# A change to a kernel

A Trainium2 kernel in Tile for eight cores. Each change is traced through the code before it is run; then its result is given, and at the end why.

## The inputs

From the reference program:

~~~python
D_MODEL = 1024
BATCH = 1
SEQ = 1024
DEPTH = 1
GDN_HEADS = 4
GDN_HEAD_DIM = 128
GDN_WIDTH = GDN_HEADS * GDN_HEAD_DIM
GDN_CONV = 4
GDN_CHUNK = 64
NSA_Q_HEADS = 8
NSA_KV_HEADS = 2
NSA_HEAD_DIM = 64
NSA_WIDTH = NSA_Q_HEADS * NSA_HEAD_DIM
NSA_KV_WIDTH = NSA_KV_HEADS * NSA_HEAD_DIM
NSA_CMP_LEN = 32
NSA_CMP_STRIDE = 16
NSA_CMP_HIDDEN = 256
NSA_SEL_LEN = 64
NSA_TOPN = 16
NSA_WINDOW = 512
NSA_QBLOCK = 64
NSA_FORCE_SCORE = 1e4
NEG_INF = -1e30
MIX_WIDTH = GDN_WIDTH + NSA_WIDTH
IN_SIZES = (GDN_WIDTH, GDN_WIDTH, GDN_WIDTH, GDN_WIDTH, GDN_HEADS, GDN_HEADS,
            NSA_WIDTH, NSA_KV_WIDTH, NSA_KV_WIDTH, NSA_KV_WIDTH, NSA_KV_WIDTH,
            NSA_KV_WIDTH, NSA_KV_WIDTH, 3 * NSA_Q_HEADS)
IN_WIDTH = 4 * GDN_WIDTH + 2 * GDN_HEADS + NSA_WIDTH + 6 * NSA_KV_WIDTH + 3 * NSA_Q_HEADS
D_FF = 2816
LN_EPS = 1e-5
RMS_EPS = 1e-6
L2_EPS = 1e-6
DN_ALPHA = (2 * DEPTH) ** 0.25
DN_BETA = (8 * DEPTH) ** -0.25
~~~

The reference program's inputs, by name, type and shape, before any split over the cores:

~~~text
x: bfloat16 [1, 1024, 1024]
ln1_g: bfloat16 [1, 1024]
ln1_b: bfloat16 [1, 1024]
ffn1_wg: bfloat16 [1, 1024, 2816]
ffn1_wu: bfloat16 [1, 1024, 2816]
ffn1_wd: bfloat16 [1, 2816, 1024]
w_in: bfloat16 [1, 1024, 3360]
gdn_conv_w: bfloat16 [1, 4, 1536]
gdn_a_log: bfloat16 [1, 4]
gdn_dt_bias: bfloat16 [1, 4]
gdn_norm_w: bfloat16 [1, 128]
nsa_cmp_pos_k: bfloat16 [1, 32, 64]
nsa_cmp_pos_v: bfloat16 [1, 32, 64]
nsa_cmp_k_w1: bfloat16 [1, 2048, 256]
nsa_cmp_k_w2: bfloat16 [1, 256, 64]
nsa_cmp_v_w1: bfloat16 [1, 2048, 256]
nsa_cmp_v_w2: bfloat16 [1, 256, 64]
w_out: bfloat16 [1, 1024, 1024]
ln2_g: bfloat16 [1, 1024]
ln2_b: bfloat16 [1, 1024]
ffn2_wg: bfloat16 [1, 1024, 2816]
ffn2_wu: bfloat16 [1, 1024, 2816]
ffn2_wd: bfloat16 [1, 2816, 1024]
ln3_g: bfloat16 [1, 1024]
ln3_b: bfloat16 [1, 1024]
~~~

## The kernel

This version passes the check below. Parts that the changes do not touch are left out, as marked.

~~~python
import random
import numpy as np
import concourse.bass as bass
from concourse import mybir
from concourse.libnrt import PhysicalAddress, get_dma_mask_from_physical, logical_to_physical_core_id
from concourse.kernels.custom_comms.operand import DstId, remote_transfer
BF = mybir.dt.bfloat16
F32 = mybir.dt.float32
ACT = mybir.ActivationFunctionType
ALU = mybir.AluOpType
AX = mybir.AxisListType
NEG = -1e30
# ... lines 13 to 19 left out
        "ffn1_wu": (None, None, "hbm"),
        "ffn1_wd": (None, "hbm", None),
        "ffn2_wg": (None, None, "hbm"),
        "ffn2_wu": (None, None, "hbm"),
        "ffn2_wd": (None, "hbm", None),
    }
def _consts():
    import ml_dtypes
    bf = ml_dtypes.bfloat16
    i = np.arange(128)
    ident = np.eye(128)
    trimask = np.where(i[None, :] <= i[:, None], 0.0, NEG)
    trimask_t = trimask.T
    wmask = np.where(i[None, :] > i[:, None], 0.0, NEG)
    lev = []
    for b in (1, 2, 4, 8, 16, 32, 64):
        r, c = i[:, None], i[None, :]
        m = (r // (2 * b) == c // (2 * b)) & ((r // b) % 2 == 1) & ((c // b) % 2 == 0)
        lev.append(-m.T.astype(np.float64))
    cb = np.concatenate([ident, trimask, trimask_t, wmask, wmask.T] + lev, axis=1).astype(bf)
# ... lines 40 to 53 stand in the diff
        for s in range(4):
            wrow[c, 0, s] = 0.0 if c - 4 + s >= 0 else NEG
        wrow[c, 1] = 1.0
    return cb, U, mc.astype(bf), mct.astype(bf), krow.reshape(8, 2, -1).astype(bf), wrow.reshape(8, 2, -1).astype(bf)
class _Tile:
    count = 0
    def __init__(self, alloc, shape, tag, bufs, psum=False, space=None, eager=False, loose=False, early=False):
        _Tile.count += 1
        self.alloc, self.shape, self.tag, self.bufs, self.psum, self.space, self.eager, self.loose, self.early = alloc, tuple(shape), tag, bufs, psum, space, eager, loose, early
        self.key, self.real, self.ops, self.slot = f"{tag} {_Tile.count}", None, [], 0
class _View:
    def __init__(self, tile, chain=()):
        self.tile, self.chain = tile, chain
    def _add(self, f, idx=None):
        return _View(self.tile, self.chain + ((f, idx),))
    def __getitem__(self, idx):
        return self._add(lambda a: a[idx], idx)
    def rearrange(self, *a, **k):
        return self._add(lambda v: v.rearrange(*a, **k))
    def unsqueeze(self, *a):
# ... lines 74 to 76 left out
    def region(self):
        t = self.tile
        n = int(np.prod(t.shape[1:]))
        if not t.psum and self.chain and self.chain[0][1] is not None:
            try:
                ids = np.arange(t.shape[0] * n).reshape(t.shape)[self.chain[0][1]]
# ... lines 83 to 87 left out
    def free(self):
        ids = np.zeros(self.tile.shape, dtype=np.int8)
# ... lines 90 to 97 left out
        return int(np.prod(ids.shape[1:]))
# ... lines 99 to 109 left out
class _Op:
    def __init__(self, eng, fn, dur, lat):
        self.eng, self.fn, self.dur, self.lat = eng, fn, dur, lat
        self.preds, self.succs, self.tiles, self.after, self.inst = {}, [], [], [], None
        self.start = self.end = None
class _Recorder:
# ... lines 116 to 119 left out
    def region(self, ap):
# ... lines 121 to 123 left out
        try:
# ... lines 125 to 130 left out
            for s, n in reversed(dims[1:]):
                if s:
                    r, pos, size = 0, 0, 1
                    while n:
                        if n & 1:
                            r |= m << (pos * s)
                            pos += size
# ... lines 138 to 144 left out
    def add(self, op, writes, reads):
        for ap, w in [(a, True) for a in writes] + [(a, False) for a in reads]:
# ... lines 147 to 150 left out
            if isinstance(ap, _View):
                if ap.tile not in op.tiles:
                    op.tiles.append(ap.tile)
# ... lines 154 to 160 left out
                    ap.tile.ops.append(op)
        for ap, w in [(a, True) for a in writes] + [(a, False) for a in reads]:
            key, p0, p1, m = self.region(ap)
            self.hist.setdefault(key, []).append((op, p0, p1, m, w))
        self.ops.append(op)
        return op
    def run(self, issue):
        ops = self.ops
        for i, o in enumerate(ops):
            o.idx = i
            for a in o.after:
                o.preds[a] = True
        lat = lambda p, o, true: (p.lat if true else 0.0) + (0.0 if p.eng == o.eng else 1.6 if o.eng == "DMA" else self.SYNC)
        for o in ops:
            for p in o.preds:
                p.succs.append(o)
        deg, topo = {o: len(o.preds) for o in ops}, [o for o in ops if not o.preds]
        for o in topo:
            for s in o.succs:
                deg[s] -= 1
                if not deg[s]:
                    topo.append(s)
# ... lines 183 to 185 left out
        for o in ops:
            for v in o.tiles:
                if v.ops[0] is o:
                    queue.setdefault(v.tag, []).append(v)
        def plan(prio):
# ... lines 191 to 193 left out
            def ready(o):
                o.ready = max((p.end + lat(p, o, tr) for p, tr in o.preds.items()), default=0.0)
                avail.setdefault(o.eng, []).append(o)
# ... lines 197 to 202 left out
            def slot(o):
                t = 0.0
                for v in o.tiles:
# ... lines 206 to 213 left out
                    when, v.slot = min((vacant(u, o), i) for i, u in enumerate(tags.setdefault(v.tag, [None] * v.bufs)))
# ... lines 215 to 221 left out
            while len(order) < len(ops):
# ... lines 223 to 247 left out
                order.append(o)
# ... lines 249 to 269 left out
        for o in order:
            o.inst = o.fn()
            for a in o.after:
                issue(o.inst, a.inst)
        self.on, self.ops, self.hist = False, [], {}
class _Engine:
    def __init__(self, rec, real, name):
        self._r, self._real, self._name = rec, real, name
    def __getattr__(self, meth):
        f = getattr(self._real, meth)
        rec, eng = self._r, self._name
        def call(*a, **k):
# ... lines 282 to 285 left out
            pos = [x for x in a if _is_ap(x)]
            if "out" not in k:
                outs, pos = outs + pos[:1], pos[1:]
            reads = pos + rest
# ... lines 290 to 292 left out
            n = o.free() if isinstance(o, _View) else int(np.prod([x for x in o.shape[1:]]))
            if meth == "tensor_reduce":
                i = k["in_"]
                n = i.free() if isinstance(i, _View) else int(np.prod(list(i.shape)[1:]))
# ... lines 297 to 312 left out
        return call
# ... lines 314 to 319 left out
def kernel(tc, ins, outs):
# ... lines 321 to 330 left out
    with tc.manual_schedule(engines={mybir.EngineType.SP, mybir.EngineType.PE, mybir.EngineType.DVE, mybir.EngineType.Activation}), tc.sbuf_pool(name="wreg", bufs=1) as wp, tc.sbuf_pool(name="sb", bufs=1) as sb, \
# ... lines 332 to 334 left out
        def place(pool, base, phase, shape, dt, name, bufs=1):
            o = cur.get(phase, base)
            n = int(np.prod(shape[1:])) * mybir.dt.size(dt)
# ... lines 338 to 354 left out
        def nbank(name="pn", shape=(128, 512), dt=F32):
            return bank(name, shape, dt, "pn")
# ... lines 357 to 362 left out
        nc.sync.dma_start(out=pre["ffn1", "wg", 0][:], in_=ins["ffn1_wg"][0, :, 0:256].rearrange("(k p) f -> p k f", p=128))
# ... lines 364 to 368 left out
        nc.sync.dma_start(out=xo[:, 0, :], in_=ins["x"][0, bass.ds(half * 128, 128), :])
        nc.sync.dma_start(out=xo[:, 1, :], in_=ins["x"][0, bass.ds(128 - half * 128, 128), :])
        cb = sb.tile([128, 12 * 128], BF, name="cb")
        nc.scalar.dma_start(out=cb[:, 0:128], in_=cb_d[:, 0:128])
        ident = cb[:, 0:128]
# ... lines 374 to 377 left out
        def load_ffn(L, behind=None, between=lambda n: None):
            wg, wu, off = [], [], 0
            for n, (a, b) in enumerate(FC):
                for lst, nm in ((wg, "wg"), (wu, "wu")):
                    o, off = off, off + 8 * (b - a) * 2
                    if (L, nm, n) in pre:
                        lst.append(pre[L, nm, n])
                        continue
                    t = wp.tile([128, 8, b - a], BF, name=f"{L}{nm}{n}", offset=o)
                    dma = nc.sync.dma_start(out=t[:], in_=ins[f"{L}_{nm}"][0, :, a:b].rearrange("(k p) f -> p k f", p=128))
                    if behind is not None and len(wu) == 0 and len(wg) == 0:
                        after(dma, behind)
                    lst.append(t)
            wd = []
            for n, (a, b) in enumerate(((0, 6), (6, 11))):
                t = wp.tile([128, b - a, 1024], BF, name=f"{L}wd{n}", offset=off)
                off += (b - a) * 2048
                nc.sync.dma_start(out=t[:], in_=ins[f"{L}_wd"][0, a * 128:b * 128, :].rearrange("(k p) f -> p k f", p=128))
                wd.append(t)
            between(3)
# ... lines 398 to 410 stand in the diff
        for t in (kall[64:128, :, 0], kwin[64:128]):
            nc.gpsimd.memset(t, 0.0)
# ... lines 413 to 418 stand in the diff
            dma = nc.sync.dma_start
            if n == 3:
                dma(out=cb[:, 128:], in_=cb_d[:, 128:])
                dma(out=U[:], in_=U_d[:, :])
# ... lines 423 to 432 stand in the diff
        R2 = 67584
        off = R2
        CH = [(2056, 2568), (2568, 3360), (1536, 2048), (512, 1024), (0, 512), (1024, 1536)]
        xown = lambda k: x1T[:, k, :]
        win = []
        for n, (a, b) in enumerate(CH):
            t = wp.tile([128, 8, b - a], BF, name=f"win{n}", offset=off)
            off += 8 * (b - a) * 2
            win.append(t)
            rec.spaces[t.name] = (off - 8 * (b - a) * 2, off)
        def load_win(n, k=0, m=8):
            a, b = CH[n]
            return nc.sync.dma_start(out=win[n][:, k:m], in_=ins["w_in"][0, 128 * k:128 * m, a:b].rearrange("(k p) f -> p k f", p=128))
        def wcol(k, a, n):
            for i, (lo, hi) in enumerate(CH):
                if lo <= a and a + n <= hi:
                    return win[i][:, k, a - lo:a - lo + n]
            raise AssertionError
        lnp = {}
        def load_ln(nm, behind=None):
            for s in ("g", "b"):
                t = sb.tile([128, 1024], BF, name=f"{nm}{s}", tag=f"ln{s}")
                dma = nc.sync.dma_start(out=t[:], in_=ins[f"{nm}_{s}"][0:1, :].partition_broadcast(128))
                if behind is not None:
                    after(dma, behind)
                lnp[nm, s] = t
        def after(dma, inst):
            if isinstance(dma, _Op):
                dma.after.append(inst)
                return
            tc.add_manual_dep(dma.ins, inst.ins.name, mybir.DependencyInfo(mybir.DependencyClass.Sync, mybir.DependencyReason.DATA), reason="load pacing")
        wba = sb.tile([128, 8, 8], BF, name="wba")
        nc.sync.dma_start(out=wba[:], in_=ins["w_in"][0, :, 2048:2056].rearrange("(k p) f -> p k f", p=128))
        def behind(inst, first):
            tc.add_manual_dep(inst.ins, first.ins.name, mybir.DependencyInfo(mybir.DependencyClass.NoSync, mybir.DependencyReason.SCHED_ONLY), reason="order")
        load_win(1, 0, 3)
        kown = sb.tile([128, 2, 2, 128], BF, name="kown")
        nc.gpsimd.memset(kown[64:128], 0.0)
        nc.gpsimd.memset(kown[64:66], 1.0)
        nc.gpsimd.memset(kown[64:65], 0.0)
# ... lines 473 to 498 stand in the diff
            open_ = {}
            def up(f0, lo, hi):
                nf = min(2, 11 - f0)
                if f0 not in open_:
                    open_[f0] = (bank("pg", (128, 2, 2, 128)), bank("pu", (128, 2, 2, 128)))
                for lst, ps in zip((wg, wu), open_[f0]):
                    for j in range(nf):
                        t, o = fslice(lst, f0 + j)
                        for i, k in enumerate((4, 0, 5, 1, 6, 7, 2, 3)):
                            nc.tensor.matmul(ps[:, j, lo:hi], lhsT=t[:, k, o:o + 128], rhs=aT(k, lo, hi), start=(i == 0), stop=(i == 7))
                if hi == 2:
                    pg, pu = open_.pop(f0)
                    sg = rot.tile([128, 2, 2, 128], BF, name="sg", tag="sg")
                    nc.scalar.activation(sg[:, :nf], pg[:, :nf], ACT.Silu)
                    nc.vector.tensor_tensor(out=hT[:, f0:f0 + nf].rearrange("p f (a b) -> p f a b", a=2), in0=pu[:, :nf], in1=sg[:, :nf], op=ALU.mult)
            for f0 in range(0, 2 * early, 2):
                up(f0, 0, 1)
            for f0 in range(0, 2 * early, 2):
                up(f0, 1, 2)
                hook(f0)
            for f0 in range(2 * early, 11, 2):
                up(f0, 0, 2)
                hook(f0)
            ym = []
            for h in (1, 0):
                for n, (a, b) in enumerate(((0, 512), (512, 1024)) if h else PIECES):
                    py = nbank("py", (128, b - a))
                    for f in range(11):
                        w = wd[0][:, f] if f < 6 else wd[1][:, f - 6]
                        nc.tensor.matmul(py[:], lhsT=hT[:, f, h * 128:(h + 1) * 128], rhs=w[:, a:b], start=(f == 0), stop=(f == 10))
                    if h == 1:
# ... lines 530 to 536 stand in the diff
        xT = ovt(1, [128, 2, 8, 128], BF, "xT")
        for h in range(2):
            pt = bank("pt", (128, 8, 128), BF)
            for k in range(8):
                nc.tensor.transpose(pt[:, k, :], xo[:, h, k * 128:(k + 1) * 128], ident)
            cp2 = nc.vector.tensor_copy if h == 0 else nc.scalar.copy
            cp2(out=xT[:, h], in_=pt[:])
        hT1 = ovt(1, [128, 11, 256], BF, "hT1")
        yo = ovt(1, [128, 1024], BF, "yo")
        yr = ovt(1, [128, 1024], BF, "yr")
        def p2p(dst, transfers_of):
            with tc.collective(replica_groups=G8, shared_outs=[dst], sems=1, alternate_barrier_sems=True) as cc:
                recv = cc.sems[0]
                for arm in tc.SwitchCoreId([mybir.EngineType.Pool], n=128):
                    me = arm.logical % 8
                    base = arm.logical - me
                    trs = []
                    for (r, s_ap, d_ap) in transfers_of(me):
                        pd = logical_to_physical_core_id(base + r, arm.node_id_4, trn_type="TRN2")
                        m = get_dma_mask_from_physical(arm.pa.phys, pd)
                        pa = PhysicalAddress.from_phys(pd)
                        trs.append(remote_transfer(dst_ids=[DstId(rid=pa.rid, pnc=pa.pnc)], dma_engine_mask=m, remote_sem=recv.sem, src=s_ap, dst=d_ap))
                    cc.remote_dma_fused(trs)
                cc.wait_inc(recv, 16, acquire=[dst])
        ea = sb.tile([128, 4], F32, name="ea")
        xa = ovt(1, [128, 1024], F32, "xa")
# ... lines 563 to 568 stand in the diff
                nc.scalar.activation(ea[:], ga[:, 0:4], ACT.Exp)
            if f0 == 0:
                nc.vector.tensor_scalar(out=xa[:], in0=xo[:, 0, :], scalar1=2.0 * ALPHA, scalar2=None, op0=ALU.mult)
            if f0 == 10:
                nc.gpsimd.tensor_scalar(out=nwh[:], in0=nw[:], scalar1=0.5, scalar2=None, op0=ALU.mult)
            if f0 == 2:
                pcw = nbank("pcw", (128, 12, 4), BF)
# ... lines 576 to 590 stand in the diff
            st = rot.tile([128, 4, 6], F32, name="bnst", tag="bnst")
            for n, (a, b) in enumerate(PIECES):
                if halves is not None:
                    halves(n, a, b)
                for c in range(a, b, 256):
                    nc.vector.bn_stats(out=st[:, c // 256, :], in_=y(c, c + 256))
            mv = rot.tile([128, 2], F32, name="mv", tag="mv")
            nc.vector.bn_aggr(out=mv[:], in_=st[:])
            rs = rot.tile([128, 2], F32, name="rs", tag="rs")
            nc.vector.tensor_scalar(out=rs[:, 0:1], in0=mv[:, 1:2], scalar1=eps_of[nm], scalar2=None, op0=ALU.add)
            nc.gpsimd.tensor_tensor(out=rs[:, 0:1], in0=rs[:, 0:1], in1=mhalf[:, 0:1], op=ALU.pow)
            nc.vector.scalar_tensor_tensor(out=rs[:, 1:2], in0=mv[:, 0:1], scalar=-1.0, in1=rs[:, 0:1], op0=ALU.mult, op1=ALU.mult)
            xh = rot.tile([128, 1024], BF, name="xh", tag="xh", bufs=1)
            for e, a, b, f in cut:
                if e == "A":
                    nc.scalar.activation(xh[:, a:b], y(a, b), ACT.Identity, scale=rs[:, 0:1], bias=rs[:, 1:2])
                else:
                    nc.vector.tensor_scalar(out=xh[:, a:b], in0=y(a, b), scalar1=mv[:, 0:1], scalar2=rs[:, 0:1], op0=ALU.subtract, op1=ALU.mult)
                for g in f:
                    g(xh)
            return xh
        def affine(xbf, xh, nm):
            nc.vector.tensor_tensor(out=xbf[:], in0=xh[:], in1=lnp[nm, "g"][:], op=ALU.mult)
            nc.vector.tensor_tensor(out=xbf[:], in0=xbf[:], in1=lnp[nm, "b"][:], op=ALU.add)
        def affine_T(dst, xh, i):
            pts = {}
            for k in (4, 5, 0, 1, 6, 7, 3, 2):
                j = k if k in (2, 3) else k // 2 + 8
                if j not in pts:
                    pts[j] = (bank if k < 3 else nbank)("pt", (128, 2, 128), BF)
                pts[k] = pts[j][:, k % 2, :]
                nc.tensor.transpose(pts[k], xh[:, k * 128:(k + 1) * 128], ident)
            for k in (4, 0, 5, 1, 6, 7, 2, 3):
                g, b = lnT[:, i, k:k + 1], lnT[:, i + 1, k:k + 1]
                if k < 3:
                    nc.scalar.activation(dst(k), pts[k], ACT.Identity, scale=g, bias=b)
                else:
# ... lines 628 to 637 stand in the diff
        halo = ovt(2, [128, 10, 56], BF, "halo")
        nc.vector.memset(halk[:, 0], 0.0)
        nc.vector.memset(halo[:, 0], 0.0)
        nc.vector.memset(halo[:, 9], 0.0)
        kc2 = ovt(2, [128, 2, 3, 144], BF, "kc2")
        nc.gpsimd.memset(kc2[:], 0.0)
        x1T = sb.tile([128, 8, 128], BF, name="x1T")
        affine_T(lambda k: x1T[:, k, :], xh, 0)
        def allgather(pairs, sems=1):
            if not rec.on:
                return gather_now(pairs, sems)
            kb = sum(int(np.prod(list(s.shape))) for _, s in pairs) * 2 / 1024
            op = _Op("POOL", lambda: gather_now(pairs, sems), 0.3, 1.2 + kb * 8 / 350)
            op.what = "allgather"
            return rec.add(op, [d for d, _ in pairs], [s for _, s in pairs])
        def gather_now(pairs, sems):
            dsts_srcs = [(_get(d), _get(s)) for d, s in pairs]
            with tc.collective(replica_groups=G8, shared_outs=[d for d, _ in dsts_srcs], sems=sems) as cc:
                if sems > 1:
                    n = [cc.remote_dma_broadcast_einops(d, s, remote_sem=cc.sems[i], repeat="R p f -> S p R f") for i, (d, s) in enumerate(dsts_srcs)]
                    return [cc.wait_inc(cc.sems[i], n[i], acquire=[d]) for i, (d, _) in enumerate(dsts_srcs)][0]
# ... lines 659 to 684 left out
        for i, (c, n) in enumerate(((2048, 8), (3336, 24))):
# ... lines 686 to 693 left out
        def load_w1(kd):
            return nc.sync.dma_start(out=w1[:, kd], in_=ins[f"nsa_cmp_{'kv'[kd]}_w1"][0, :, :].rearrange("(p r) h -> r p h", r=128))
        nc.scalar.activation(tiny[:], sp[:, 0:1], ACT.Tanh)
        project(0, tails[:, 0:4])
        got = nc.vector.tensor_copy(out=raw[:, 4:8, 0:3], in_=halk[:, bass.ds(pid_v, 1)].rearrange("p o k t -> p (o k) t"))
        after(load_win(0), got_k)
        after(load_w1(0), got_k)
        def project_nq():
            pq = nbank("pq", (128, 4, 128))
# ... lines 703 to 705 left out
            qv = qT[0:64].rearrange("p v (j h) t -> p (v j) h t", h=2)
            for h in range(2):
                nc.scalar.mul(out=qv[:, :, h, :], in_=pq[h * 64:(h + 1) * 64], mul=0.125)
        def project_kcvc():
            pc = nbank("pc", (128, 2, 128))
            for kd, c in enumerate((2568, 2696)):
                for k in range(8):
                    nc.tensor.matmul(pc[:, kd, :], lhsT=wcol(k, c, 128), rhs=xown(k), start=(k == 0), stop=(k == 7))
            nc.vector.tensor_copy(out=hso[:, 24:56].rearrange("p (a b) -> p a b", b=16), in_=pc[:, :, 0:16])
            nc.vector.tensor_copy(out=rkc[:, :, 0:128], in_=pc[:])
        def project_kv(half):
          if half == 0:
            pk = bank("pk", (128, 2, 128))
            for i, c in enumerate((2824, 3080)):
                for k in range(8):
                    nc.tensor.matmul(pk[:, i, :], lhsT=wcol(k, c, 128), rhs=xown(k), start=(k == 0), stop=(k == 7))
            for kv in range(2):
                nc.vector.tensor_copy(out=kown[0:64, :, kv, :], in_=pk[kv * 64:(kv + 1) * 64, :, :])
          else:
            pv = bank("pv", (128, 2, 2, 64))
            for i, c in enumerate((2952, 3208)):
# ... lines 727 to 751 left out
        for r, w in enumerate((U, ones_b)):
# ... lines 753 to 764 left out
        def project_z():
            pz = nbank("pz")
# ... lines 767 to 792 left out
        ib = ident.unsqueeze(1).broadcast_to([128, 4, 128])
# ... lines 794 to 808 left out
        def gdn():
# ... lines 810 to 812 left out
            def decay(a):
                pE = bank("pE", (128, 4, 128))
                for h in range(4):
                    for i in range(3):
                        nc.tensor.matmul(pE[:, h, :], lhsT=v3[:, i, 4 * a + h:4 * a + h + 1].broadcast_to([128, 128]), rhs=ident, start=(i == 0), stop=False)
                    nc.tensor.matmul(pE[:, h, :], lhsT=ident, rhs=trimT, start=False, stop=True)
# ... lines 819 to 823 left out
            after(load_w1(1), allgather([(halo[:, 1:9], hso[:])]))
# ... lines 825 to 829 left out
            for h in range(4):
                nc.tensor.matmul(pbc[:, h, :], lhsT=rkb[:, h:h + 1].broadcast_to([128, 128]), rhs=ident, start=True, stop=True)
# ... lines 832 to 845 left out
            for l in range(7):
# ... lines 847 to 851 left out
                nB.append(t)
# ... lines 853 to 855 left out
            for a in range(2):
                px = bank("px", (128, 2, 128), BF)
                for h in range(2):
                    nc.tensor.transpose(px[:, h, :], XT[a][:, h, :], ident)
                x = mk["X"][a]()
                cp[a](x[:], px[:])
                X.append(x)
# ... lines 863 to 868 left out
            kd_ = mid([128, 4, 128], BF, "kd")()
# ... lines 870 to 872 left out
            def natural(c0):
                pn = nbank("pn", (128, 4, 128), BF)
                for h in range(4):
                    nc.tensor.transpose(pn[:, h, :], cv[:, c0 + h, :], ident)
                return pn
            def side(l):
# ... lines 879 to 882 left out
                if l == 2:
                    decay(1)
                    pm = nbank("pm", (128, 4, 128))
# ... lines 886 to 896 left out
            for l in range(1, 7):
                Z = []
                for a in range(2):
                    pz_ = bank("pZ", (128, 2, 128))
                    if a:
                        nc.tensor.matmul(pz_[:], lhsT=ident, rhs=ib[:, 0:2], start=True, stop=True)
# ... lines 903 to 909 left out
                    Z.append(z)
                yield 1
                nX, nXT = [], []
                for a in range(2):
                    if l < 6:
# ... lines 915 to 919 left out
                        nX.append(x)
# ... lines 921 to 925 left out
                    nXT.append(xt)
# ... lines 927 to 948 left out
            for h in range(4):
                nc.tensor.matmul(pQ[:, h, :], lhsT=nW[:, h, :], rhs=PT[:, h, :], start=True, stop=False)
                nc.tensor.matmul(pQ[:, h, :], lhsT=qe[:, h, :], rhs=ident, start=False, stop=True)
# ... lines 952 to 955 left out
            for a in range(2):
                nc.vector.memset(Sall[a][:, 0], 0.0)
                got = nc.vector.tensor_copy(out=Sall[a][:, 1], in_=mball[a][:, 0, 1])
            keep["got"] = got
# ... lines 960 to 970 left out
                nc.tensor.matmul(pOg[:, h, :], lhsT=PT[:, h, :], rhs=Us[:, h, :], start=True, stop=False)
                nc.tensor.matmul(pOg[:, h, :], lhsT=QS[:, h, :], rhs=So[:, h, :], start=False, stop=True)
            rq = sb.tile([128, 4], F32, name="rq")
            nc.vector.tensor_scalar(out=rq[:], in0=rn[:, 0], scalar1=float(128.0 ** -0.5), scalar2=None, op0=ALU.mult)
            osq = turn([128, 4, 128], BF, "osq", "osq", bufs=1)
            oss = sb.tile([128, 4], F32, name="oss")
            for h in range(4):
                nc.scalar.activation(osq[:, h, :], pOg[:, h, :], ACT.Square, scale=rq[:, h:h + 1], accum_out=oss[:, h:h + 1])
            nc.vector.tensor_scalar(out=oss[:], in0=oss[:], scalar1=1.0 / 128, scalar2=1e-6, op0=ALU.mult, op1=ALU.add)
            orr = sb.tile([128, 4, 1], F32, name="orr")
            nc.gpsimd.tensor_tensor(out=orr[:, :, 0], in0=oss[:], in1=mhalf[:, 0:4], op=ALU.pow)
            yield 2
            nc.vector.tensor_tensor(out=orr[:, :, 0], in0=orr[:, :, 0], in1=rq[:], op=ALU.mult)
            for h in range(4):
                nc.vector.scalar_tensor_tensor(out=ogd[:, h, :], in0=pOg[:, h, :], scalar=orr[:, h, :], in1=zs[:, h, :], op0=ALU.mult, op1=ALU.mult)
        onsa = sb.tile([128, 8, 64], BF, name="onsa")
        def branch_tiles(br, kv):
            if br == 1:
                return [(kown[:, 0, kv, :], vown[:, 0, kv, :], trim, trimT, 128)] + \
                       [(kall[:, j, 0, kv, :], vall[:, j, 0, kv, :], None, None, 128) for j in range(7)]
# ... lines 991 to 997 stand in the diff
        def maxima(kv, br):
            tl = branch_tiles(br, kv)
            n = len(tl)
            banks = [[(gq, i) for i in range(i0, i0 + 4)] for gq in range(4) for i0 in range(0, n - 3, 4)]
            if n % 4:
                banks.append([(gq, n - 1) for gq in range(4)])
            for part in banks:
                pS = nbank("pS", (128, 4, 128))
                for s, (gq, i) in enumerate(part):
                    kt, vt, mq, mk_, _ = tl[i]
                    nc.tensor.matmul(pS[:, s, :], lhsT=qT[:, kv, gq, :], rhs=kt, start=True, stop=(mq is None))
                    if mq is not None:
                        nc.tensor.matmul(pS[:, s, :], lhsT=ident, rhs=mq, start=False, stop=True)
                gq, i = part[0]
                dst = mx[:, kv, gq, br - 1, i:i + 4] if part[1][0] == gq else mx[:, kv, :, br - 1, i]
# ... lines 1013 to 1033 stand in the diff
            return qa
        def finish(br, kv, po):
            cf = turn([128, 4, 1], F32, "cf", "cf")
            nc.vector.tensor_scalar(out=cf[:, :, 0], in0=po[:, :, 64], scalar1=1e-30, scalar2=None, op0=ALU.max)
            nc.vector.reciprocal(out=cf[:], in_=cf[:])
            nc.vector.tensor_tensor(out=cf[:, :, 0], in0=cf[:, :, 0], in1=gate[:, br, kv], op=ALU.mult)
            ob = turn([128, 4, 64], F32, "ob", "ob", bufs=3)
            nc.vector.tensor_tensor(out=ob[:], in0=po[:, :, 0:64], in1=cf[:].broadcast_to([128, 4, 64]), op=ALU.mult)
            if kv in obs:
                last = len(obs[kv][1]) == 2
                dst = onsa[:, 4 * kv:4 * kv + 4, :] if last else ob[:]
                nc.vector.tensor_tensor(out=dst, in0=obs[kv][0][:], in1=ob[:], op=ALU.add)
            obs[kv] = (ob, obs.get(kv, (None, []))[1] + [br])
        def attend(order):
            steps = [(o, i) for o in order for i in range(len(branch_tiles(*o)))]
            D = 2
            qas, pes, pos_ = {}, {}, {}
            for s in range(len(steps) + D):
                if s + 1 < len(steps) + 1 and s < len(steps):
                    for nx in (s, s + 1):
                        if nx < len(steps) and steps[nx][1] == 0 and steps[nx][0] not in qas:
                            qas[steps[nx][0]] = prep(*steps[nx][0])
                    o, i = steps[s]
                    kt, vt, mq, mk_, n = branch_tiles(*o)[i]
                    pT = nbank("pT", (128, 4, 128))
                    nc.tensor.matmul(pT[:n], lhsT=kt, rhs=qas[o][:], start=True, stop=(mk_ is None))
                    if mk_ is not None:
                        nc.tensor.matmul(pT[:n], lhsT=ident[:n, :n], rhs=mk_.unsqueeze(1).broadcast_to([n, 4, 128]), start=False, stop=True)
                    pe = mkpe()
                    nc.scalar.activation(pe[:n], pT[:n], ACT.Exp)
                    pes[s] = pe
                if s >= D:
                    o, i = steps[s - D]
                    tl = branch_tiles(*o)
                    kt, vt, mq, mk_, n = tl[i]
                    if i == 0:
                        pos_[o] = bank("po", (128, 4, 65))
                    pe = pes.pop(s - D)
                    for gq in range(4):
                        nc.tensor.matmul(pos_[o][:, gq, :], lhsT=pe[:n, gq, :], rhs=vt, start=(i == 0 and gq == 0), stop=(i == len(tl) - 1), skip_group_check=True)
                    if i == len(tl) - 1:
# ... lines 1075 to 1086 stand in the diff
            after(load_win(2), keep["kall"])
            load_ln("ln1", keep["kall"])
            wo = place(wp, R2, "r2_wo", [128, 8, 1024], BF, "wo")()
            keep["wo"] = wo
            after(nc.sync.dma_start(out=wo[:], in_=ins["w_out"][0, :, :].rearrange("(k p) f -> p k f", p=128)), keep["kall"])
            yield
            u = (x for kv, br in ((0, 2), (0, 1), (1, 2), (1, 1)) for x in maxima(kv, br))
            for _ in range(5):
                next(u)
                yield
            ph = nbank("ph", (128, 4, 24))
            for kd in range(2):
                kv5 = kc2[:, kd].rearrange("p v (m t) -> p v m t", t=16)
                for ht in range(2):
                    for p in range(16):
                        t0 = 2 * p
                        rhs = kv5[:, :, 0:8, t0] if t0 < 16 else kv5[:, :, 1:9, t0 - 16]
                        nc.tensor.matmul(ph[:, 2 * kd + ht, :].rearrange("p (v m) -> p v m", m=8), lhsT=w1[:, kd, p, ht * 128:(ht + 1) * 128], rhs=rhs, start=(p == 0), stop=(p == 15))
                    next(u)
                    yield
            pcol = sb.tile([128, 4, 1], F32, name="pcol")
            nc.vector.tensor_copy(out=pcol[:], in_=ph[:, :, 16:17])
            hx = sb.tile([128, 4, 16], F32, name="hx")
            nc.vector.tensor_tensor(out=hx[:], in0=ph[:, :, 0:16], in1=pcol[:].broadcast_to([128, 4, 16]), op=ALU.add)
            h2 = sb.tile([128, 4, 16], F32, name="h2")
            nc.vector.tensor_tensor(out=h2[:], in0=hx[:], in1=hx[:], op=ALU.mult)
            nc.vector.tensor_scalar(out=h2[:], in0=h2[:], scalar1=0.044715, scalar2=1.0, op0=ALU.mult, op1=ALU.add)
            nc.vector.tensor_tensor(out=h2[:], in0=h2[:], in1=hx[:], op=ALU.mult)
            nc.vector.tensor_scalar(out=h2[:], in0=h2[:], scalar1=float(-2.0 * np.sqrt(2.0 / np.pi)), scalar2=80.0, op0=ALU.mult, op1=ALU.min)
            h3 = sb.tile([128, 4, 16], F32, name="h3")
            nc.scalar.activation(h3[:], h2[:], ACT.Exp)
            yield
            nc.vector.tensor_scalar(out=h3[:], in0=h3[:], scalar1=1.0, scalar2=None, op0=ALU.add)
# ... lines 1120 to 1144 stand in the diff
                next(u, None)
                if i == 4:
                    affine(x1, xh, "ln1")
                    nc.vector.tensor_scalar(out=x1[:], in0=x1[:], scalar1=ALPHA, scalar2=None, op0=ALU.mult)
                yield
            for _ in u:
                yield
            yield from attend([(2, 1), (1, 1), (0, 1)])
        other = nsa()
        for n in gdn():
            for _ in range(n):
                next(other, None)
        for _ in other:
            pass
        wo = keep["wo"]
        mixT = sb.tile([128, 8, 128], BF, name="mixT", tag="mixT")
        pw = [bank("pwo") for _ in range(2)]
        parts = [(0, [ogd[:, h, :] for h in range(4)], nc.vector.tensor_copy)] + \
                [(4 + 2 * kv, [onsa[:, 4 * kv + 2 * h:4 * kv + 2 * h + 2, :].rearrange("p a b -> p (a b)") for h in range(2)], nc.scalar.copy) for kv in range(2)]
        for k0, srcs, copy in parts:
            pmx = bank("pmx", (128, len(srcs), 128), BF)
            for h, src in enumerate(srcs):
                nc.tensor.transpose(pmx[:, h, :], src, ident)
            copy(out=mixT[:, k0:k0 + len(srcs)], in_=pmx[:])
            for n in range(2):
# ... lines 1170 to 1174 left out
                if not k0:
                    nc.tensor.matmul(pw[n][:], lhsT=ident, rhs=x1[:, n * 512:(n + 1) * 512], start=False, stop=False)
        rec.run(after)
        W2 = load_ffn("ffn2", keep["got"].inst)
        load_ln("ln2")
        table(ACT.Silu)
        warm(8, nbank("pw_"))
# ... lines 1182 to 1199 left out
        x3 = [ovt(4, [128, b - a], BF, f"x3{i}") for i, (a, b) in enumerate(OUT)]
        oall = [place(wp, R2 + 29184, "r2_o", [128, 8, b - a], BF, f"oall{i}")() for i, (a, b) in enumerate(OUT)]
# ... lines 1202 to 1227 left out
~~~

## The check

Each version is built for the chip and then run in the instruction-level simulator with its race detector on. The run must end, and the outputs must be finite and agree with the reference within bounds. A version can fail by a data race, a semaphore race, a deadlock, NaN or inf, wrong values, a read of memory that it has not written, or a refusal by the build. The simulator fills memory that was never written with NaN and refuses most reads of bytes that still belong to an earlier tile. Tile gives a tile its slot at its first write; tiles of one tag take their slots in the order in which the code first writes them, while other ready work may be reordered; a deadlock over slots is found when the kernel is built. The race detector takes semaphore waits and drains, with what follows from them, as order. Queue order serves between TensorE's matmuls and transposes, except in the row-tile case below; on another engine it does not order a compute instruction's write after an earlier compute instruction's read, whatever the distance. It also counts as data races, when nothing orders them, two engines on one PSUM bank and 32-partition quadrant, reads included; two matmuls from different row tiles of one tiling mode into one bank and quadrant; and two Pool instructions in which different Q7 cores both read or both write the same 16 partitions, the cores being counted from each operand's start partition. A wait on an engine's compute instruction covers its earlier compute instructions. Most reads of SBUF or PSUM bytes last written under another tensor's name are refused, padding included.

## Change 1, to the kernel above

~~~diff
--- before.py
+++ after.py
@@ -40,14 +40,14 @@
     U = (i[:, None] <= i[None, :]).astype(bf)
     n = np.arange(64)
     mc = np.zeros((8, 128, 64))
-    mct = np.zeros((8, 64, 128))
+    mct = np.zeros((8, 128, 128))
     krow = np.zeros((8, 2, 8, 2, 128))
     wrow = np.zeros((8, 2, 4, 2, 128))
     for c in range(8):
         t = 128 * c + i
         ok = (16 * n[None, :] + 31 <= t[:, None]) & (n[None, :] < 63)
         mc[c] = np.where(ok, 0.0, NEG)
-        mct[c] = mc[c].T
+        mct[c, :64] = mc[c].T
         for j in range(8):
             krow[c, 0, j] = 0.0 if j < c else NEG
         krow[c, 1] = 1.0
@@ -398,13 +398,14 @@
             return wg, wu, wd
         U = sb.tile([128, 128], BF, name="U")
         mc = sb.tile([128, 64], BF, name="mc")
-        mct = sb.tile([64, 128], BF, name="mct")
+        mct = sb.tile([128, 128], BF, name="mct")
         cw = place(ov, 22016, "ov_cw", [4, 1536], BF, "cw")()
         lnr = rot.tile([32, 128], BF, name="lnr", bufs=1)
         pos = sb.tile([32, 2, 64], BF, name="pos")
         ga = sb.tile([128, 8], BF, name="ga")
         nw = sb.tile([128, 128], BF, name="nw")
-        w2 = sb.tile([128, 2, 2, 64], BF, name="w2c")
+        w2 = sb.tile([128, 2, 2, 128], BF, name="w2c")
+        nc.gpsimd.memset(w2[:], 0.0)
         kall = sb.tile([128, 8, 2, 2, 128], BF, name="kall")
         vall = sb.tile([128, 8, 2, 2, 65], BF, name="vall")
         kwin = sb.tile([128, 4, 2, 128], BF, name="kwin")
@@ -413,6 +414,8 @@
         nc.scalar.dma_start(out=cw[:], in_=ins["gdn_conv_w"][0, :, :])
         for i, nm in enumerate(("ln1_g", "ln1_b", "ln2_g", "ln2_b")):
             nc.scalar.dma_start(out=lnr[8 * i:8 * i + 8, :], in_=ins[nm][0, :].rearrange("(k p) -> k p", p=128))
+        for kd, v in enumerate("kv"):
+            nc.scalar.dma_start(out=pos[:, kd, :], in_=ins[f"nsa_cmp_pos_{v}"][0, :, :])
         nc.scalar.dma_start(out=ga[:, 0:4], in_=ins["gdn_a_log"][0:1, :].partition_broadcast(128))
         nc.scalar.dma_start(out=ga[:, 4:8], in_=ins["gdn_dt_bias"][0:1, :].partition_broadcast(128))
         def small_loads(n):
@@ -423,10 +426,8 @@
                 dma(out=nw[:], in_=ins["gdn_norm_w"][0:1, :].partition_broadcast(128))
                 dma(out=mc[:], in_=mc_d[bass.ds(pid_sp, 1), :, :].rearrange("o q n -> (o q) n"))
                 dma(out=mct[:], in_=mct_d[bass.ds(pid_sp, 1), :, :].rearrange("o q n -> (o q) n"))
-                dma(out=pos[:, 0, :], in_=ins["nsa_cmp_pos_k"][0, :, :])
-                dma(out=pos[:, 1, :], in_=ins["nsa_cmp_pos_v"][0, :, :])
                 for kd, s in enumerate("kv"):
-                    dma(out=w2[:, kd], in_=ins[f"nsa_cmp_{s}_w2"][0, :, :].rearrange("(t r) d -> r t d", r=128))
+                    dma(out=w2[:, kd, :, 0:64], in_=ins[f"nsa_cmp_{s}_w2"][0, :, :].rearrange("(t r) d -> r t d", r=128))
                 dma(out=kall[64:66, :, 0], in_=krow_d[bass.ds(pid_sp, 1), :, :].rearrange("o r (a c d) -> (o r) a c d", a=8, c=2))
                 dma(out=kwin[64:66], in_=wrow_d[bass.ds(pid_sp, 1), :, :].rearrange("o r (a c d) -> (o r) a c d", a=4, c=2))
         W1 = load_ffn("ffn1", between=small_loads)
@@ -473,26 +474,34 @@
         qT = sb.tile([128, 2, 4, 128], BF, name="qT")
         nc.gpsimd.memset(qT[64:128], 0.0)
         nc.gpsimd.memset(qT[64:65], 1.0)
-        kcmp = sb.tile([128, 2, 64], BF, name="kcmp")
+        kcmp = sb.tile([128, 2, 128], BF, name="kcmp")
+        nc.gpsimd.memset(kcmp[0:64], 0.0)
+        vcT = sb.tile([128, 2, 128], BF, name="vcT")
+        nc.gpsimd.memset(vcT[:], 0.0)
         nc.gpsimd.memset(kcmp[64:128], 0.0)
-        nc.gpsimd.memset(kcmp[64:66], 1.0)
+        nc.gpsimd.memset(kcmp[64:66, :, 0:64], 1.0)
         nc.gpsimd.memset(kcmp[64:65], 0.0)
         vown = sb.tile([128, 2, 2, 65], BF, name="vown")
         nc.gpsimd.memset(vown[:, :, :, 64:65], 1.0)
-        vcmp = sb.tile([64, 2, 65], BF, name="vcmp")
-        nc.gpsimd.memset(vcmp[:, :, 64:65], 1.0)
+        vcmp = sb.tile([128, 2, 65], BF, name="vcmp")
+        nc.gpsimd.memset(vcmp[64:128], 0.0)
+        nc.gpsimd.memset(vcmp[0:64, :, 64:65], 1.0)
         mhalf = sb.tile([128, 8], F32, name="mhalf")
         nc.gpsimd.memset(mhalf[:], -0.5)
         ones_b = sb.tile([128, 128], BF, name="ones_b")
         nc.gpsimd.memset(ones_b[:], 1.0)
         one_b = sb.tile([128, 1], BF, name="one_b")
         nc.gpsimd.memset(one_b[:], 1.0)
-        nm2 = sb.tile([128, 2, 3, 4, 2], BF, name="nm2")
+        nm2 = sb.tile([128, 112], BF, name="nm2")
+        nmo = {k: 8 * i for i, k in enumerate(((0, 2), (0, 1), (0, 0), (1, 0), (1, 2), (1, 1)))}
+        def nmax(kv, br):
+            return nm2[:, 64 + nmo[kv, br]:72 + nmo[kv, br]].rearrange("p (g t) -> p g t", t=2)[:, :, 1]
         nc.gpsimd.memset(nm2[:], 1.0)
         def fslice(lst, f):
             for (a, b), t in zip(FC, lst):
                 if a <= f * 128 < b:
                     return t, f * 128 - a
+        sent = []
         PIECES = ((0, 512), (512, 768), (768, 1024))
         def ffn(W, aT, hT, yo, early, hook=lambda f0: None):
             wg, wu, wd = W
@@ -530,7 +539,7 @@
                         if n == 0:
                             nc.scalar.copy(out=yo[:, 0:512], in_=py[:])
                         else:
-                            nc.vector.tensor_copy(out=yo[:, 512:1024], in_=py[:])
+                            sent.append(nc.vector.tensor_copy(out=yo[:, 512:1024], in_=py[:]))
                     else:
                         ym.append(py)
             return ym
@@ -563,6 +572,7 @@
         nwh = sb.tile([128, 128], BF, name="nwh")
         cwT = sb.tile([128, 48, 1], BF, name="cwT")
         lnT = sb.tile([128, 4, 8], F32, name="lnT")
+        posT = sb.tile([128, 32], BF, name="posT")
         dg = [place(wp, 0, "r1_mid", [128, 16, 128], BF, f"dg{i}") for i in range(3)]
         def setup(f0):
             if f0 == 10:
@@ -576,15 +586,21 @@
                 for c in range(12):
                     nc.tensor.transpose(pcw[:, c, :], cw[:, c * 128:(c + 1) * 128], ident[0:4, 0:4])
                 nc.vector.tensor_scalar(out=cwT[:, :, 0], in0=pcw[:].rearrange("p a b -> p (a b)"), scalar1=0.5, scalar2=None, op0=ALU.mult)
-                plr = nbank("plr", (128, 32), BF)
-                nc.tensor.transpose(plr[:], lnr[:], ident[0:32, 0:32])
-                nc.vector.tensor_copy(out=lnT[:].rearrange("p a b -> p (a b)"), in_=plr[:])
+                plr = nbank("plr", (128, 2, 32), BF)
+                nc.tensor.transpose(plr[:, 0], lnr[:], ident[0:32, 0:32])
+                nc.tensor.transpose(plr[:, 1], pos[:].rearrange("p a b -> p (a b)"), ident[0:32, 0:32])
+                nc.vector.tensor_copy(out=posT[:], in_=plr[:, 1])
+                nc.vector.tensor_copy(out=lnT[:].rearrange("p a b -> p (a b)"), in_=plr[:, 0])
             i = {4: 0, 6: 1, 8: 2}.get(f0)
             if i is not None:
                 dg[i] = dg[i]()
                 nc.vector.tensor_tensor(out=dg[i][:], in0=ident.unsqueeze(1).broadcast_to([128, 16, 128]), in1=cwT[:, 16 * i:16 * i + 16].broadcast_to([128, 16, 128]), op=ALU.mult)
         ym = ffn(W1, lambda k, lo, hi: xT[:, lo:hi, k, :], hT1, yo, 1, setup)
         warm(9, bank("pu"))
+        after(load_win(1, 3), sent[0])
+        load_win(3)
+        load_win(4)
+        load_win(5)
         p2p(yr[:], lambda me: [(me ^ 1, yo[:], yr[:])])
         eps_of = {"ln1": 4e-5, "ln2": 1e-5, "ln3": 4e-5}
         def norm(y, halves, nm, cut):
@@ -628,10 +644,6 @@
                     nc.vector.tensor_scalar(out=dst(k), in0=pts[k], scalar1=g, scalar2=b, op0=ALU.mult, op1=ALU.add)
         y1 = ovt(1, [128, 1024], F32, "y1")
         got = nc.vector.tensor_tensor(out=xa[:], in0=xa[:], in1=yr[:], op=ALU.add)
-        after(load_win(1, 3), got)
-        load_win(3)
-        load_win(4)
-        load_win(5)
         xh = norm(lambda a, b: y1[:, a:b], lambda n, a, b: nc.vector.tensor_tensor(out=y1[:, a:b], in0=ym[n][:], in1=xa[:, a:b], op=ALU.add), "ln1",
                   [("D", 512, 768, ()), ("A", 0, 256, ()), ("D", 768, 1024, ()), ("A", 256, 384, ()), ("D", 384, 512, ())])
         halk = ovt(2, [128, 9, 4, 3], BF, "halk")
@@ -991,7 +1003,7 @@
             if br == 2:
                 return [(kown[:, 1, kv, :], vown[:, 1, kv, :], trim, trimT, 128)] + \
                        [(kwin[:, s, kv, :], vwin[:, s, kv, :], wm if s == 0 else None, wmT if s == 0 else None, 128) for s in range(4)]
-            return [(kcmp[:, kv, :], vcmp[:, kv, :], mc[:], mct[:], 64)]
+            return [(kcmp[:, kv, :], vcmp[:, kv, :], mc[:], mct[:], 128)]
         mx = sb.tile([128, 2, 4, 2, 8], F32, name="mx")
         mm = sb.tile([128, 2, 3, 4], F32, name="mm")
         x1 = sb.tile([128, 1024], BF, name="x1", tag="x1")
@@ -1013,21 +1025,21 @@
                 red = nc.vector.tensor_reduce(out=dst, in_=pS[:], axis=AX.X, op=ALU.max)
                 if part is banks[-1]:
                     nc.vector.tensor_reduce(out=mm[:, kv, br], in_=mx[:, kv, :, br - 1, 0:n], axis=AX.X, op=ALU.max)
-                    nc.vector.tensor_scalar(out=nm2[:, kv, br, :, 1], in0=mm[:, kv, br], scalar1=-1.0, scalar2=None, op0=ALU.mult)
+                    nc.vector.tensor_scalar(out=nmax(kv, br), in0=mm[:, kv, br], scalar1=-1.0, scalar2=None, op0=ALU.mult)
                 yield
         def maxima_cmp(kv):
             pS = nbank("pSc", (128, 4, 64))
             for gq in range(4):
-                nc.tensor.matmul(pS[:, gq, :], lhsT=qT[:, kv, gq, :], rhs=kcmp[:, kv, :], start=True, stop=False)
+                nc.tensor.matmul(pS[:, gq, :], lhsT=qT[:, kv, gq, :], rhs=kcmp[:, kv, 0:64], start=True, stop=False)
                 nc.tensor.matmul(pS[:, gq, :], lhsT=ident, rhs=mc[:], start=False, stop=True)
             nc.vector.tensor_reduce(out=mm[:, kv, 0], in_=pS[:], axis=AX.X, op=ALU.max)
-            nc.vector.tensor_scalar(out=nm2[:, kv, 0, :, 1], in0=mm[:, kv, 0], scalar1=-1e29, scalar2=-1.0, op0=ALU.max, op1=ALU.mult)
+            nc.vector.tensor_scalar(out=nmax(kv, 0), in0=mm[:, kv, 0], scalar1=-1e29, scalar2=-1.0, op0=ALU.max, op1=ALU.mult)
         mkpe = place(wp, R2 + 16384, "r2_pe", [128, 4, 128], BF, "pe", bufs=4)
         obs = {}
         def prep(br, kv):
             pr_ = nbank("pmr", (128, 4, 128))
             for gq in range(4):
-                nc.tensor.matmul(pr_[64:66, gq, :], lhsT=nm2[:, kv, br, gq, :], rhs=ident, start=True, stop=True)
+                nc.tensor.matmul(pr_[0:66, gq, :], lhsT=nm2[:, nmo[kv, br] + 2 * gq:nmo[kv, br] + 2 * gq + 66], rhs=ident, start=True, stop=True)
             qa = turn([128, 4, 128], BF, "qa", "qa")
             nc.vector.tensor_copy(out=qa[:], in_=qT[:, kv])
             nc.scalar.copy(out=qa[64:66], in_=pr_[64:66])
@@ -1075,12 +1087,9 @@
                         finish(*o, pos_[o])
                 yield
         def nsa():
-            ppos = nbank("ppos", (64, 2, 32), BF)
-            for kd in range(2):
-                nc.tensor.transpose(ppos[:, kd, :], pos[:, kd, :], ident[0:32, 0:32])
             for kd in range(2):
                 for par in range(2):
-                    nc.vector.tensor_copy(out=kc2[par * 64:(par + 1) * 64, kd, 2, 0:32].rearrange("p (a b) -> p a b", b=2)[:, :, 0], in_=ppos[:, kd, :].rearrange("p (a b) -> p a b", b=2)[:, :, par])
+                    nc.vector.tensor_copy(out=kc2[par * 64:(par + 1) * 64, kd, 2, 0:32].rearrange("p (a b) -> p a b", b=2)[:, :, 0], in_=posT[kd * 64:(kd + 1) * 64, :].rearrange("p (a b) -> p a b", b=2)[:, :, par])
             for kv in range(2):
                 nc.vector.tensor_copy(out=kc2[0:64, :, kv, :], in_=rkc[kv * 64:(kv + 1) * 64, :, :])
                 nc.vector.tensor_copy(out=kc2[64:128, :, kv, 0:143], in_=rkc[kv * 64:(kv + 1) * 64, :, 1:144])
@@ -1120,25 +1129,24 @@
             nc.vector.reciprocal(out=h3[:], in_=h3[:])
             hg = sb.tile([128, 4, 16], BF, name="hg")
             nc.vector.tensor_tensor(out=hg[:], in0=h3[:], in1=hx[:], op=ALU.mult)
-            pcm = nbank("pcm", (64, 2, 16))
+            pcm = nbank("pcm", (128, 2, 16))
             for kd in range(2):
                 for ht in range(2):
                     nc.tensor.matmul(pcm[:, kd, :], lhsT=w2[:, kd, ht, :], rhs=hg[:, 2 * kd + ht, :], start=(ht == 0), stop=(ht == 1))
             cown = sb.tile([64, 2, 16], BF, name="cown")
-            nc.vector.tensor_copy(out=cown[:], in_=pcm[:])
+            nc.vector.tensor_copy(out=cown[:], in_=pcm[0:64])
             call = sb.tile([64, 8, 2, 2, 8], BF, name="call")
             allgather([(call[:].rearrange("p r a b c -> p r (a b c)"), cown[:].rearrange("p a b -> p (a b)"))])
             for _ in range(4):
                 next(u)
                 yield
-            nc.vector.tensor_copy(out=kcmp[0:64].rearrange("p v (r m) -> p v r m", m=8), in_=call[:, :, 0].rearrange("p r v m -> p v r m"))
-            vcT = sb.tile([64, 2, 64], BF, name="vcT")
-            nc.vector.tensor_copy(out=vcT[:].rearrange("p v (r m) -> p v r m", m=8), in_=call[:, :, 1].rearrange("p r v m -> p v r m"))
-            pvc = nbank("pvc", (64, 2, 64), BF)
+            nc.vector.tensor_copy(out=kcmp[0:64, :, 0:64].rearrange("p v (r m) -> p v r m", m=8), in_=call[:, :, 0].rearrange("p r v m -> p v r m"))
+            nc.vector.tensor_copy(out=vcT[0:64, :, 0:64].rearrange("p v (r m) -> p v r m", m=8), in_=call[:, :, 1].rearrange("p r v m -> p v r m"))
+            pvc = nbank("pvc", (128, 2, 128), BF)
             for kv in range(2):
-                nc.tensor.transpose(pvc[:, kv, :], vcT[:, kv, :], ident[0:64, 0:64])
+                nc.tensor.transpose(pvc[:, kv, :], vcT[:, kv, :], ident)
             maxima_cmp(0)
-            nc.vector.tensor_copy(out=vcmp[:, :, 0:64], in_=pvc[:])
+            nc.vector.tensor_copy(out=vcmp[0:64, :, 0:64], in_=pvc[0:64, :, 0:64])
             maxima_cmp(1)
             yield
             for i, _ in enumerate(attend([(2, 0), (1, 0), (0, 0)])):
~~~

### Trace

1. Hunks in order.
 - `_consts`: `mct` becomes (8, 128, 128), with rows 64 to 127 zero.
 - Tiles: `mct` [128,128]; `w2` [128,2,2,128] plus a Pool memset.
 - `pos` moves from the `n == 3` SP loads to the ACT queue; the `w2` DMA writes columns 0:64.
 - `kcmp` [128,2,128], `vcT` [128,2,128] created early, `vcmp` [128,2,65], `nm2` [128,112] with `nmo`/`nmax`, list `sent`.
 - `ffn`: one copy is appended to `sent`.
 - `posT`; `plr` gains a second transpose; four `load_win` calls move ahead of `p2p`.
 - `branch_tiles`: width 128. `maxima`, `maxima_cmp`, `prep`: new nm2 indexing, output `pr_[0:66]`.
 - `nsa`: `ppos` removed, `posT` read. `pcm` and `pvc` become 128 partitions.

2. Constants and `mct`. `mct[c, :64] = mc[c].T` puts a (64,128) block into a (128,128) page. The load `"o q n -> (o q) n"` then gives 128 rows for a 128-row tile. The declaration of `mct_d` is left out. Row 64 onwards is 0.0, so it is written and finite.

3. `w2`. Pool memsets the whole tile; the later DMA writes `w2[:, kd, :, 0:64]`, shape [128,2,64], matching `"(t r) d -> r t d"`. That is an overlapping write on another queue, on one tile under one name, so Tile adds the wait. `lhsT=w2[:, kd, ht, :]` is 128 columns and `pcm[:, kd, :]` is 128 partitions by 16. Columns 64 to 127 give zero rows; `cown` reads `pcm[0:64]`. Group kd=0 closes before kd=1 starts, so the bit clearing of `start` touches no open sum.

4. `pos` to `posT`. Is `pos` fully written before its transpose? Two ACT DMAs fill `pos[:, 0, :]` and `pos[:, 1, :]`, all of [32,2,64]. The transpose of the [32,128] view gives [128,32], with partition kd*64+d, into `plr[:, 1]`; `plr` is 128 bytes per partition in one bank. The PSUM page of the Trainium skill says a 2-byte transpose overwrites and writes pairs as 4-byte words; 32 elements starting at byte 64 are whole aligned words, so `plr[:, 0]` is safe. DVE evacuates both.
 The later copy takes `posT[kd * 64:(kd + 1) * 64, :]`, a [64,16] stride-2 view, into partitions `par*64` onwards. The removed `ppos[:, kd, :]` held the same value at partition d. It has one input, so no two-input quadrant rule applies. Values agree.

5. Compressed keys. For pad columns 64 to 127: rows 0:64 come from `memset(kcmp[0:64], 0.0)`; rows 64:128 are zeroed, and only `kcmp[64:66, :, 0:64]` gets 1.0. So a pad key is zero in all 128 rows. In `attend`, the pad score is 0 plus the `mct` row 0, `pe` = 1. Does this enter the sum? `vcmp[64:128]` is zero in all 65 columns, and the ones go only to `vcmp[0:64, :, 64:65]`. Both numerator and denominator get 0. The real columns still have row 64 = 0 and row 65 = 1.
 `maxima_cmp` reads `kcmp[:, kv, 0:64]` into (128,4,64), matching `mc` [128,64].
 Pool overlaps: `kcmp[64:128]`, `[64:66]` and `[64:65]` all start at partition 64, so the same core holds partitions 64 to 79. `kcmp[0:64]` is disjoint from them. The two `vcmp` memsets are disjoint too.

6. `vcT`. The Pool memset writes the whole tile; DVE then fills [0:64, :, 0:64]. Each transpose reads 128x128 written values and writes 128 partitions of `pvc`, 512 bytes in one bank. `vcmp[0:64, :, 0:64]` takes `pvc[0:64, :, 0:64]`, partition n, column d, which is the earlier layout.

7. `nm2` offsets: (kv,br) (0,2)=0, (0,1)=8, (0,0)=16, (1,0)=24, (1,2)=32, (1,1)=40. `nmax` writes odd elements of [64+o, 72+o). `prep` takes columns o+2gq to o+2gq+65. Its columns 64 and 65 are nm2[64+o+2gq] = 1.0 and nm2[65+o+2gq] = -max of gq. First: o=0, gq=0: 0 to 65. Middle: o=24, gq=1: 26 to 91. Last: o=40, gq=3: 46 to 111, inside 112. Output rows 64 and 65 therefore hold 1 and -max, and `qa[64:66]` takes exactly these.

8. Could the extra 64 columns spoil something? They are 1.0 or other maxima, written by the whole-tile memset. The greatest magnitude is 1e29, and its products with identity zeros are 0, so rows 0:64 stay finite and are unread. New dependencies: kv=0 preps read at most column 16+6+65 = 87, all kv=0 slots. Are those all written by then? `maxima` yields 5 for br 2 (four banks and the remainder) and 8 for br 1, 13 per kv; the calls before are 5+4+4 = 13. `maxima_cmp(0)` follows. The kv=1 maxima run during the kv=0 attention and write 96 to 111, untouched by those reads. The kv=1 preps come after `for _ in u`. No new write-after-read binds, and the recorder's `region` with Tile's tracking covers the reads that do.

9. PSUM shape in `prep`: 66 output partitions by 128 columns per gq, four slices in one 2 KiB bank, each start/stop pair complete on its own. A later `start` clears bits, not data. ACT reads rows 64:66 after the matmuls; Tile orders a same-bank pair of engines.

10. Moved window loads. `sent[0]` is ffn1's DVE copy for h=1, n=1, present when `after(load_win(1, 3), sent[0])` runs; `after` and `load_win` are defined earlier, and the former `got` was likewise an instruction returned by `nc.vector`. Byte ranges: win3 96640 to 104832, win4 to 113024, win5 to 121216. `wd` of ffn1 spans 45056 to 67584 (wg and wu take 2·8·1408·2 = 45056).
 Suspicion: does the earlier load overwrite `wd` while h=0 still multiplies? `sent[0]` alone would not stop it, since h=0 follows h=1 on PE. But the win tiles start at R2 = 67584, where `wd` ends, so they share no byte with it. So these loads need no wait on those matmuls.

11. Can the wait on `sent[0]` loop? The loads sit on SP. ffn1's remaining matmuls need `hT1` and `wd`, whose DMAs precede on SP; `p2p` names only Pool in its arms and moves `yo` to `yr`. Neither `sent[0]` nor the h=0 matmuls depends on a later SP instruction. No cycle. `load_win(1, 3)` continues the win1 tile begun by `load_win(1, 0, 3)`.

12. Space. `w2` grows 512 bytes, `kcmp` 256, `vcT` 256, `nm2` 128, `posT` 64, about 1.2 KiB in all; `mct` and `vcmp` only gain partitions. The pool total cannot be formed from the printed lines. PSUM loses `ppos`; `plr` stays within one bank.

13. Weighing. No fault was found. The first suspicion was an early win3/win4 write over `wd`; it is closed because the win tiles start where `wd` ends. Next come the padded compressed columns, closed by `nc.gpsimd.memset(vcmp[64:128], 0.0)`. Remaining doubt lies in the undisplayed `mct_d` declaration and the SBUF total. The forecast is a pass.

Verdict before the run: it passes the check (chance of passing: 87 in 100).

### Result

The version passed the check.

## Why change 1 passed

A near version produced NaN or inf:

~~~text
concourse.bass_interp.WorkerFailure: Worker process crashed during simulation: 1 (exit code 1)
Worker 1 raised bass_rust.NonfiniteError: dt.float32@pT_1987_set:[[512, 128], [1, 512]]_acted has 7936 nonfinite elements, 12.109375%
~~~

From that version to this one:

~~~diff
--- before.py
+++ after.py
@@ -480,5 +480,5 @@
         nc.gpsimd.memset(vcT[:], 0.0)
         nc.gpsimd.memset(kcmp[64:128], 0.0)
-        nc.gpsimd.memset(kcmp[64:66], 1.0)
+        nc.gpsimd.memset(kcmp[64:66, :, 0:64], 1.0)
         nc.gpsimd.memset(kcmp[64:65], 0.0)
         vown = sb.tile([128, 2, 2, 65], BF, name="vown")
~~~

The easiest place to break is the 64 pad columns added to `kcmp`, because `branch_tiles` now sends 128 keys of the compressed branch through `Exp`.

Row 65 of `qa` carries the negated maximum. `maxima_cmp` clamps the maximum with `scalar1=-1e29, scalar2=-1.0`. A query with no allowed compressed key therefore holds about 1e29 there. For real keys, `mc` and `mct` add -1e30, so the score stays far below zero and `Exp` gives 0. The pad rows of `mct[c, :64] = mc[c].T` are 0.0 and give no such cover. What keeps a pad score at 0 is `nc.gpsimd.memset(kcmp[64:66, :, 0:64], 1.0)`, which leaves row 65 of the pad columns at zero.

The near version wrote 1.0 across the whole of `kcmp[64:66]`. A pad score was then the negated maximum, and the exponential of 1e29 is infinite. The count fits exactly: `16 * n + 31 <= t` fails for every n at t = 0 to 30, so 31 queries x 4 heads x 64 pad keys = 7936, which is 12.109375% of 128 x 512. Only c = 0 has such queries; how the message's worker number maps to it is not printed.

The deciding rule comes from the code's arithmetic, confirmed by the message's count.

The trace in hindsight. The forecast was right. Step 5 decided it: it found "a pad key is zero in all 128 rows" from the slice `kcmp[64:66, :, 0:64]`. It did not follow the other case, row 65 at 1.0 against 1e29.

Step 13 is incomplete where it says the padded columns are "closed by `nc.gpsimd.memset(vcmp[64:128], 0.0)`". That line removes a finite pad weight, but the message reports nonfinite values at the `Exp` itself, before `vcmp` is used. Both lines are needed: the sliced `kcmp` memset keeps the pad weight finite, and the zero `vcmp` rows then remove it.

The recounted offsets and columns hold. The `mct_d` declaration and the SBUF total rested on left-out lines; the pass settles both doubts for the simulated build. Nothing here was run on a chip.

To carry over. When an attention tile is padded with extra keys, trace every augmented row of a pad column through the exponential, using the largest shift any query can carry; a zero value row does not make an infinite weight harmless.
